# A change to a kernel

A Trainium2 kernel in Tile for eight cores. Each change is traced through the code before it is run; then its result is given, and at the end why.

## The inputs

From the reference program:

~~~python
D_MODEL = 1024
BATCH = 1
SEQ = 512
DEPTH = 1
SB_HEADS = 8
SB_HEAD_DIM = 64
SB_WIDTH = SB_HEADS * SB_HEAD_DIM
Q_BLOCK = 128
CONV_WIDTH = D_MODEL // 2
CONV_K = 3
MEM_LEN = 256
MEM_HEADS = 4
MEM_HEAD_DIM = D_MODEL // MEM_HEADS
FFN_HIDDEN = -(-8 * D_MODEL // (3 * 256)) * 256
EPS = 1e-6
IN_SPLITS = (SB_WIDTH, SB_WIDTH, SB_WIDTH, CONV_WIDTH, CONV_WIDTH, CONV_WIDTH, D_MODEL, D_MODEL)
IN_WIDTH = sum(IN_SPLITS)
kernel_name = "hybrid_stickbreak_shortconv_memxattn_swiglu"
_drawn_inputs = setup_float32
def setup_float32(seed: int = 0) -> dict:
    key = jax.random.key(0)
    ks = jax.random.split(key, 20)
    f32 = jnp.float32
    def w(k, shape, fan_in):
        return jax.random.normal(k, shape, f32) * (fan_in ** -0.5)
    def gain(k, shape):
        return 1.0 + 0.05 * jax.random.normal(k, shape, f32)
    return {
        "x": jax.random.normal(ks[0], (BATCH, SEQ, D_MODEL), f32),
        "mem": jax.random.normal(ks[1], (BATCH, MEM_LEN, D_MODEL), f32),
        "norm_mix": gain(ks[2], (DEPTH, D_MODEL)),
        "w_in": w(ks[3], (DEPTH, D_MODEL, IN_WIDTH), D_MODEL),
        "conv_w": w(ks[4], (DEPTH, CONV_K, CONV_WIDTH), CONV_K),
        "w_branch_a": w(ks[5], (DEPTH, SB_WIDTH, D_MODEL), SB_WIDTH),
        "w_branch_b": w(ks[6], (DEPTH, CONV_WIDTH, D_MODEL), CONV_WIDTH),
        "w_mix_out": w(ks[7], (DEPTH, D_MODEL, D_MODEL), D_MODEL),
        "norm_mem_q": gain(ks[8], (DEPTH, D_MODEL)),
        "norm_mem_kv": gain(ks[9], (DEPTH, D_MODEL)),
        "w_mem_q": w(ks[10], (DEPTH, D_MODEL, D_MODEL), D_MODEL),
        "w_mem_kv": w(ks[11], (DEPTH, D_MODEL, 2 * D_MODEL), D_MODEL),
        "w_mem_o": w(ks[12], (DEPTH, D_MODEL, D_MODEL), D_MODEL),
        "norm_ffn": gain(ks[13], (DEPTH, D_MODEL)),
        "w_ffn_in": w(ks[14], (DEPTH, D_MODEL, 2 * FFN_HIDDEN), D_MODEL),
        "w_ffn_out": w(ks[15], (DEPTH, FFN_HIDDEN, D_MODEL), FFN_HIDDEN),
        "norm_final": gain(ks[16], (D_MODEL,)),
    }
def setup_float32(seed=0):
    import zlib
    import numpy as np
    out = dict(_drawn_inputs(seed))
    spreads = {}
    factors = {'norm_mem_q': 8.0, 'norm_mem_kv': 8.0, 'norm_ffn': 8.0}
    for name, (base, spread) in spreads.items():
        noise = np.random.default_rng([zlib.crc32(name.encode()), seed]).standard_normal(out[name].shape)
        drawn = base * np.exp(spread * noise) if base else spread * noise
        out[name] = __import__('jax').numpy.asarray(drawn.astype(out[name].dtype))
    for name, factor in factors.items():
        out[name] = (out[name] * factor).astype(out[name].dtype)
    return out
def setup_inputs():
    return {k: jnp.asarray(v).astype(jnp.bfloat16) for k, v in setup_float32(0).items()}
~~~

## The kernel

This version passes the check below.

~~~python
from concourse import mybir
import concourse.bass as bass
from concourse.libnrt import (
    TRN2_NUM_CORES_PER_NODE as NODE,
    PhysicalAddress,
    get_dma_mask_from_physical,
    logical_to_physical_core_id,
)
AF = mybir.ActivationFunctionType
OP = mybir.AluOpType
AX = mybir.AxisListType
BF = mybir.dt.bfloat16
F16 = mybir.dt.float16
F32 = mybir.dt.float32
EPS = 1e-6
NEG = -1e30
GROUPS = [list(range(8))]
def input_shard_spec():
    eight = ("core_a", "core_b", "hbm")
    return {
        "conv_w": (None, None, eight),
        "w_mem_kv": (None, None, eight),
        "w_ffn_out": (None, eight, None),
    }
def kernel(tc, ins, outs):
    nc = tc.nc
    with tc.manual_schedule():
        body(tc, nc, ins, outs)
def body(tc, nc, ins, outs):
    x, mem, w_in = ins["x"][0], ins["mem"][0], ins["w_in"][0]
    out = outs[0][0]
    pe, dve, act, pool, sp = nc.tensor, nc.vector, nc.scalar, nc.gpsimd, nc.sync
    HALF = (slice(0, 4), slice(4, 8))
    CHUNKS = (((0, 256),), ((0, 192), (192, 64)))
    PIECES = (((0, 128),), ((0, 64), (64, 64)))
    with tc.sbuf_pool(name="sb", bufs=1) as sb, tc.psum_pool(name="ps", bufs=8) as pp:
        def T(shape, dt, name, tag=None):
            return sb.tile(shape, dt, name=name, tag=tag or name)
        def P(shape, dt, name):
            return pp.tile(shape, dt, name=name, tag="bank")
        kvR = T([128, 8, 512], F16, "kvR")
        gR = T([128, 8, 2, 64], F16, "gR")
        oyR = T([128, 8, 64], F16, "oyR")
        hfR = [T([128, 8, 4, 32], BF, f"hfR{i}") for i in range(2)] + [T([128, 8, 8, 32], BF, "hfR2")]
        r2R = T([128, 8, 64], F32, "r2R")
        rsR = [[T([128, 8, c], BF, f"rsR{g}{o}") for o, c in CHUNKS[g]] for g in range(2)]
        outR = T([128, 2, 8, 256], BF, "outR")
        vec0 = T([8, 128], BF, "vec0")
        vecs = T([35, 128], BF, "vecs")
        dve.memset(vecs[32:35, :], 0.0)
        act.preload_act_table_set("natural_log_exp_and_others")
        xn_ = T([128, 4, 1024], BF, "xn", "B")
        xn = [xn_[:, t] for t in range(4)]
        act.dma_start(out=vec0[:], in_=ins["norm_mix"][0].rearrange("(k p) -> k p", p=128))
        for t in range(4):
            (sp, act)[t // 2].dma_start(out=xn[t], in_=x[t * 128:(t + 1) * 128, :])
        pid = sp.partition_id()
        pid_pe = pe.partition_id()
        side = pid_pe // 4
        wt = [T([128, 8, 128], BF, f"wt{t}") for t in range(3)]
        w6 = w_in[:, 0:3072].rearrange("(k p) (a b c) -> p k a b c", p=128, a=2, b=3, c=512)
        def load_wt(j):
            sp.dma_start(out=wt[j][:, :, 0:64], in_=w6[:, :, 0, j, bass.ds(pid * 64, 64)])
            sp.dma_start(out=wt[j][:, :, 64:128], in_=w6[:, :, 1, j, bass.ds(pid * 64, 64)])
        load_wt(0)
        load_wt(1)
        mn = [T([128, 1024], BF, f"mn{t}", f"N{t}") for t in range(2)]
        for t in range(2):
            sp.dma_start(out=mn[t][:], in_=mem[t * 128:(t + 1) * 128, :])
        load_wt(2)
        wg = T([128, 8, 256], BF, "wg")
        sp.dma_start(out=wg[:], in_=w_in[:, bass.ds(pid * 256 + 3072, 256)].rearrange("(k p) c -> p k c", p=128))
        wkv = T([128, 8, 256], BF, "wkv", "V")
        sp.dma_start(out=wkv[:], in_=ins["w_mem_kv"][0].rearrange("(k p) c -> p k c", p=128))
        gate, paced = [], []
        def load(dst, src):
            d = sp.dma_start(out=dst, in_=src)
            if len(paced) >= 4:
                gate.append(paced[-4])
            while gate:
                tc.add_manual_dep(d.ins, gate.pop().ins.name,
                                  mybir.DependencyInfo(mybir.DependencyClass.Sync, mybir.DependencyReason.DATA),
                                  reason="paced load")
            paced.append(d)
            return d
        wab = T([128, 8, 1024], BF, "wab")
        for i in range(4):
            for lo, key in ((0, "w_branch_a"), (64, "w_branch_b")):
                load(wab[lo:lo + 64, i * 2:i * 2 + 2], ins[key][0].rearrange("(r p) c -> p r c", p=64)[:, i * 2:i * 2 + 2])
        def big(name, key, pieces=(1,) * 8):
            t = T([128, 8, 1024], BF, name)
            src = ins[key][0].rearrange("(k p) c -> p k c", p=128)
            k = 0
            for n in pieces:
                load(t[:, k:k + n], src[:, k:k + n])
                k += n
            return t
        wmix = big("wmix", "w_mix_out")
        wmq = big("wmq", "w_mem_q", (1,) * 6 + (2,))
        wmo = big("wmo", "w_mem_o")
        wfi = T([128, 8, 2, 352], BF, "wfi")
        def load_wfi(k2, js=(0, 1)):
            for j in js:
                d = load(wfi[:, k2 * 2:k2 * 2 + 2, j, :],
                     ins["w_ffn_in"][0][k2 * 256:(k2 + 1) * 256, bass.ds(pid * 352 + 2816 * j, 352)].rearrange("(k p) c -> p k c", p=128))
        load_wfi(0)
        load_wfi(1, (0,))
        idb = T([128, 128], BF, "idb")
        idh = T([128, 128], F16, "idh")
        idf = T([128, 128], F32, "idf")
        maskb = T([128, 128], BF, "maskb")
        ntri = T([128, 128], F16, "ntri")
        nones = T([128, 128], F16, "nones")
        onesb = T([128, 128], BF, "onesb")
        self32 = T([128, 128], F32, "self32")
        v4 = T([128, 4, 64], F16, "v4")
        epst = T([128, 1], F32, "epst")
        dve.memset(epst[:], EPS)
        def eye(t):
            pool.memset(t[:], 0.0)
            pool.affine_select(out=t[:], in_=t[:], compare_op=OP.not_equal, fill=1.0, base=0,
                               pattern=[[-1, 128]], channel_multiplier=1)
        eye(idb)
        for i, n in enumerate(("norm_mix", "norm_mem_q", "norm_mem_kv", "norm_ffn")):
            if i:
                pool.dma_start(out=vecs[i * 8:(i + 1) * 8, :], in_=ins[n][0].rearrange("(k p) -> k p", p=128))
        pool.memset(vecs[0:8, :], 0.0)
        pool.dma_start(out=vecs[32:35, 64:128], in_=ins["conv_w"][0])
        eye(idf)
        dve.memset(outR[:], 0.0)
        def keep_warm(n, rhs=None):
            rhs = idb[:] if rhs is None else rhs
            ps = P([128, 512], F32, "warm")
            for _ in range(n):
                pe.matmul(ps[:, 0:rhs.shape[-1]], lhsT=idb[:], rhs=rhs, start=True, stop=True)
        with tc.collective(
            replica_groups=GROUPS, sems=13,
            shared_outs=[kvR[:], gR[:], oyR[:], *[t[:] for t in hfR], r2R[:], *[t[:] for g in rsR for t in g], outR[:]],
        ) as cc:
            s_kv, s_g, s_oy, s_n, *s_q = cc.sems
            s_h, s_r, s_o = s_q[0:3], (s_q[3:4], s_q[4:6]), (s_q[6:7], s_q[7:9])
            def send(sem, dst, src, **kw):
                inc = cc.remote_dma_broadcast_einops(dst, src, remote_sem=sem, **kw)
                cc.wait_inc(sem, inc, acquire=[dst])
            last_exp = [None]
            def rsqrt(dst, src):
                act.activation(out=dst, in_=src, func=AF.Ln, bias=epst[:])
                last_exp[0] = act.activation(out=dst, in_=dst, func=AF.Exp, scale=-0.5)
            AG = dict(repeat="R P F -> S P R F")
            pool.memset(maskb[:], 0.0)
            pool.affine_select(out=maskb[:], in_=maskb[:], compare_op=OP.is_gt, fill=NEG, base=0,
                               pattern=[[1, 128]], channel_multiplier=-1)
            eye(idh)
            pool.memset(ntri[:], -1.0)
            pool.affine_select(out=ntri[:], in_=ntri[:], compare_op=OP.is_ge, fill=0.0, base=0,
                               pattern=[[-1, 128]], channel_multiplier=1)
            pool.memset(nones[:], -1.0)
            pool.memset(onesb[:], 1.0 / 1024)
            pool.tensor_tensor(out=self32[:, 0:64], in0=idf[:, 0:64], in1=idf[:, 64:128], op=OP.add)
            pool.tensor_tensor(out=self32[:, 0:32], in0=self32[:, 0:32], in1=self32[:, 32:64], op=OP.add)
            pool.tensor_scalar(out=self32[:, 0:32], in0=self32[:, 0:32], scalar1=1.0 / 1024, scalar2=None, op0=OP.mult)
            for j in range(1, 4):
                pool.tensor_copy(self32[:, j * 32:j * 32 + 32], self32[:, 0:32])
            ss = T([128, 4], F32, "ss")
            rstd = T([128, 4], F32, "rstd")
            sqd = [T([128, 1024], BF, f"sqd{i}", f"S{i}") for i in range(2)]
            def sq_act(t, c, col):
                act.activation(out=sqd[0][:, c], in_=xn[t][:, c], func=AF.Square, scale=1.0 / 32,
                               accum_out=ss[:, col:col + 1])
            def sq_dve(t, c, col):
                dve.scalar_tensor_tensor(out=sqd[1][:, c], in0=xn[t][:, c], scalar=1.0 / 1024, in1=xn[t][:, c],
                                         op0=OP.mult, op1=OP.mult, accum_out=ss[:, col:col + 1])
            ALL = slice(0, 1024)
            sq_act(0, ALL, 0)
            sq_dve(1, ALL, 1)
            sq_act(2, ALL, 2)
            keep_warm(18)
            tps = [P([128, 2, 512], BF, f"tp{i}") for i in range(4)]
            vps = P([128, 48], BF, "vps")
            gv = T([128, 35], F32, "gv")
            gm = T([128, 8], F32, "gm")
            for t in range(4):
                for k in range(8):
                    pe.transpose(tps[k // 2][:, k % 2, t * 128:(t + 1) * 128], xn[t][:, k * 128:(k + 1) * 128], idb[:])
                if t == 1:
                    pe.transpose(vps[:, 40:48], vec0[:], idb[0:8, 0:8])
                    dve.tensor_copy(gm[:], vps[:, 40:48])
            xT = T([128, 8, 512], F16, "xT", "X")
            for k in range(8):
                if k in (2, 3, 6, 7):
                    act.activation(out=xT[:, k, :], in_=tps[k // 2][:, k % 2, :], func=AF.Copy, scale=gm[:, k:k + 1])
                else:
                    dve.tensor_scalar(out=xT[:, k, :], in0=tps[k // 2][:, k % 2, :], scalar1=gm[:, k:k + 1], scalar2=None,
                                      op0=OP.mult)
            sq_dve(3, ALL, 3)
            rsqrt(rstd[:], ss[:])
            rhl = T([128, 2, 4], BF, "rhl")
            dve.tensor_copy(rhl[:, 0], rstd[:])
            dve.tensor_tensor(out=rhl[:, 1], in0=rstd[:], in1=rhl[:, 0], op=OP.subtract)
            def proj(ps, w, ks):
                for k in ks:
                    pe.matmul(ps[:], lhsT=w[:, k, :], rhs=xT[:, k, :], start=(k == 0), stop=(k == 7))
            p0 = P([128, 512], F32, "pj0")
            rbp = P([128, 512], F32, "rbp")
            proj(p0, wt[0], (0, 2, 1, 3, 4, 5, 6, 7))
            p1 = P([128, 512], F32, "pj1")
            proj(p1, wt[1], range(4))
            for t in range(4):
                for j in range(2):
                    pe.matmul(rbp[:, t * 128:(t + 1) * 128], lhsT=rhl[:, j, t:t + 1].broadcast_to([128, 128]), rhs=idb[:],
                              start=(j == 0), stop=(j == 1))
            pe.transpose(vps[:, 0:35], vecs[:], idb[0:35, 0:35])
            proj(p1, wt[1], range(4, 8))
            dve.tensor_copy(gv[:], vps[:, 0:35])
            rb = T([128, 512], F32, "rb")
            act.copy(rb[:], rbp[:])
            qu = T([128, 512], F16, "qu")
            kb_ = T([128, 512], F16, "kb")
            vc = T([128, 512], F16, "vc")
            dve.tensor_tensor(out=qu[:], in0=p0[:], in1=rb[:], op=OP.mult)
            dve.scalar_tensor_tensor(out=kb_[:], in0=p1[:], scalar=0.125, in1=rb[:], op0=OP.mult, op1=OP.mult)
            mss = T([128, 2], F32, "mss")
            mrs = T([128, 2], F32, "mrs")
            for t in range(2):
                act.activation(out=sqd[0][:], in_=mn[t][:], func=AF.Square, scale=1.0 / 32, accum_out=mss[:, t:t + 1])
            H = slice(64, 128)
            dg = T([128, 3, 64], BF, "dg")
            for j in range(3):
                pool.tensor_scalar(out=dg[H, j, :], in0=idb[H, 64:128], scalar1=gv[H, 32 + j:33 + j], scalar2=8.0,
                                   op0=OP.mult, op1=OP.mult)
            uc = T([128, 514], F16, "uc")
            pool.memset(uc[H, 0:2], 0.0)
            p2 = P([128, 512], F32, "pj2")
            proj(p2, wt[2], range(4))
            z = {kb: P([128, 512], F32, f"z{kb}") for kb in range(4)}
            for kb in (3, 2, 1, 0):
                W = 512 - kb * 128
                pe.matmul(z[kb][:, 0:W], lhsT=kb_[0:64, kb * 128:(kb + 1) * 128], rhs=qu[0:64, kb * 128:512],
                          start=True, stop=False, skip_group_check=True)
            for kb in (3, 2, 1, 0):
                pe.matmul(z[kb][:, 0:128], lhsT=idb[:], rhs=maskb[:], start=False, stop=True, skip_group_check=True)
            proj(p2, wt[2], range(4, 8))
            pool.tensor_copy(qu[0:64, :], rb[0:64, :])
            vc = T([128, 512], F16, "vc")
            vtp = P([128, 4, 128], F16, "vtp")
            spl = T([128, 4, 512], F16, "spl", "SPL")
            wT = T([128, 4, 512], F16, "wT")
            az = T([128, 4, 512], F32, "az", "A")
            WD = {kb: 512 - kb * 128 for kb in range(4)}
            def clamp(kb):
                dve.tensor_scalar(out=az[:, kb, 0:WD[kb]], in0=z[kb][:, 0:WD[kb]], scalar1=40.0, scalar2=None, op0=OP.min)
            def e_ln(kb):
                act.activation(out=az[:, kb, 0:WD[kb]], in_=az[:, kb, 0:WD[kb]], func=AF.Exp)
                act.activation(out=az[:, kb, 0:WD[kb]], in_=az[:, kb, 0:WD[kb]], func=AF.Ln, bias=1.0)
            def splus(kb):
                dve.scalar_tensor_tensor(out=spl[:, kb, 0:WD[kb]], in0=z[kb][:, 0:WD[kb]], scalar=0.0,
                                         in1=az[:, kb, 0:WD[kb]], op0=OP.add, op1=OP.max)
            def suffix(kb):
                for k2 in range(3, kb - 1, -1):
                    off = (k2 - kb) * 128
                    pe.matmul(z[kb][:, off:WD[kb]], lhsT=(ntri if k2 == kb else nones)[:], rhs=spl[:, k2, 0:WD[k2]],
                              start=False, stop=(k2 == kb), skip_group_check=True)
            def wexp(kb):
                act.activation(out=wT[:, kb, 0:WD[kb]], in_=z[kb][:, 0:WD[kb]], func=AF.Exp)
            def av(kb):
                pe.matmul(op_[0:64, kb * 128:512], lhsT=v4[:, kb, :], rhs=wT[:, kb, 0:WD[kb]], start=(kb == 3),
                          stop=(kb == 0), skip_group_check=True)
            gl = T([128, 8, 2, 64], F16, "gl")
            def gevac(j):
                return dve.tensor_tensor(out=gl[:, :, j, :], in0=pg[j][:].rearrange("p (s i) -> p s i", s=8),
                                  in1=rb[:].rearrange("p (s i) -> p s i", s=8), op=OP.mult)
            oy = T([128, 512], F16, "oy")
            pg = [P([128, 512], F32, "pg0"), None]
            wg_ = [wg[:, :, 0:128], wg[:, :, 128:256]]
            clamp(3)
            clamp(2)
            e_ln(3)
            clamp(1)
            splus(3)
            clamp(0)
            e_ln(2)
            splus(2)
            dve.tensor_tensor(out=vc[:], in0=p2[:], in1=qu[:], op=OP.mult)
            pool.tensor_tensor(out=uc[H, 2:514], in0=vc[H, :], in1=rb[H, :], op=OP.mult)
            e_ln(1)
            suffix(3)
            proj(pg[0], wg_[0], range(4))
            for t in range(4):
                pe.transpose(vtp[:, t, :], vc[:, t * 128:(t + 1) * 128], idh[:])
            dve.tensor_copy(v4[:], vtp[:, :, 0:64])
            splus(1)
            suffix(2)
            e_ln(0)
            wexp(3)
            wexp(2)
            suffix(1)
            op_ = P([128, 512], F32, "op_")
            av(3)
            av(2)
            splus(0)
            wexp(1)
            suffix(0)
            wexp(0)
            yp = P([128, 512], F32, "yp")
            for j in range(3):
                pe.matmul(yp[H, :], lhsT=dg[H, j, :], rhs=uc[H, j:j + 512], start=(j == 0), stop=(j == 2))
            av(1)
            dve.tensor_tensor(out=oy[H, :], in0=yp[H, :], in1=kb_[H, :], op=OP.mult)
            av(0)
            proj(pg[0], wg_[0], range(4, 8))
            pg[1] = P([128, 512], F32, "pg1")
            proj(pg[1], wg_[1], range(8))
            AB = T([128, 2, 8, 256], F16, "AB", "mT")
            for i in range(2):
                pool.tensor_copy(AB[:, 0, i * 4:i * 4 + 4, :], wkv[:, i * 4:i * 4 + 4, :])
            rsqrt(mrs[:], mss[:])
            dgm = T([128, 2, 128], F16, "dgm")
            for t in range(2):
                pool.tensor_scalar(out=dgm[:, t, :], in0=idb[:], scalar1=mrs[:, t:t + 1], scalar2=None, op0=OP.mult)
            act.copy(oy[0:64, :], op_[0:64, :])
            act.preload_act_table_set("sigmoid_and_others")
            send(s_oy, oyR[:], oy[:].rearrange("p (s i) -> p s i", s=8), rearrange="R P S F -> S P R F")
            gevac(0)
            gevac(1)
            send(s_g, gR[:].rearrange("p r a i -> p r (a i)"), gl[:].rearrange("p s a i -> p s (a i)"),
                 rearrange="R P S F -> S P R F")
            for k2 in range(4):
                mtp = P([128, 2, 256], F32, f"mtp{k2}")
                for kk in range(2):
                    k = k2 * 2 + kk
                    for t in range(2):
                        pe.matmul(mtp[:, kk, t * 128:(t + 1) * 128], lhsT=mn[t][:, k * 128:(k + 1) * 128],
                                  rhs=dgm[:, t, :], start=True, stop=True, skip_group_check=True)
                for kk in range(2):
                    k = k2 * 2 + kk
                    if k2 % 2 == 0:
                        act.activation(out=AB[:, 1, k, :], in_=mtp[:, kk, :], func=AF.Copy, scale=gv[:, 16 + k:17 + k])
                    else:
                        dve.tensor_scalar(out=AB[:, 1, k, :], in0=mtp[:, kk, :], scalar1=gv[:, 16 + k:17 + k], scalar2=None,
                                          op0=OP.mult)
            xoT = T([128, 8, 64], BF, "xoT")
            xop = P([128, 8, 64], F32, "xop")
            for k in range(8):
                pe.matmul(xop[:, k, :], lhsT=xn_[:, bass.ds(pid_pe // 2, 1), k * 128:(k + 1) * 128].rearrange("p a c -> p (a c)"),
                          rhs=idb[:, bass.ds((pid_pe % 2) * 64, 64)], start=(k == 0), stop=(k == 7), skip_group_check=True)
            sg = T([128, 2, 8, 64], F32, "sg", "SPL")
            act.copy(xoT[:], xop[:])
            pa = [P([128, 4, 64], F32, f"pa{i}") for i in range(2)]
            pb = [P([128, 4, 64], F32, f"pb{i}") for i in range(2)]
            for m in range(8):
                for r in range(8):
                    for lo, ps in ((0, pa[m // 4]), (64, pb[m // 4])):
                        pe.matmul(ps[:, m % 4, :], lhsT=wab[lo:lo + 64, r, m * 128:(m + 1) * 128],
                                  rhs=oyR[lo:lo + 64, r, :], start=(m % 4 == 0 and r == 0), stop=(m % 4 == 3 and r == 7),
                                  skip_group_check=True)
            for i in range(2):
                for j in range(2):
                    act.activation(out=sg[:, j, HALF[i]], func=AF.Sigmoid,
                                   in_=gR[:, j * 4:(j + 1) * 4].rearrange("p r m i -> p (r m) i")[:, HALF[i]])
            kvp = [P([128, 256], F32, f"kvp{t}") for t in range(2)]
            opnd = [AB[:, bass.ds(i, 1)].rearrange("p a k c -> p (a k) c") for i in (side, 1 - side)]
            for t in range(2):
                for k in range(8):
                    pe.matmul(kvp[t][:], lhsT=opnd[0][:, k, t * 128:(t + 1) * 128], rhs=opnd[1][:, k, :],
                              start=(k == 0), stop=(k == 7))
            kvl = T([128, 2, 256], F16, "kvl")
            for t in range(2):
                act.copy(kvl[:, t, :], kvp[t][:])
            send(s_kv, kvR[:], kvl[:].rearrange("p a b -> p (a b)"), **AG)
            act.preload_act_table_set("natural_log_exp_and_others")
            mg = T([128, 8, 64], F16, "mg")
            ta = T([128, 8, 64], F32, "ta", "M0")
            tb = T([128, 8, 64], F32, "tb", "M1")
            for i, s in enumerate(HALF):
                dve.tensor_tensor(out=ta[:, s], in0=sg[:, 0, s], in1=pa[i][:], op=OP.mult)
                dve.tensor_tensor(out=tb[:, s], in0=sg[:, 1, s], in1=pb[i][:], op=OP.mult)
                dve.tensor_tensor(out=mg[:, s], in0=ta[:, s], in1=tb[:, s], op=OP.add)
            def dense(w, rhs, res, resI, name, mid=None, late=False):
                ps = [P([128, 4, 64], F32, f"{name}{i}") for i in range(2)]
                if res is not None:
                    for i, s in enumerate(HALF):
                        pe.matmul(ps[i][:].rearrange("p a b -> p (a b)"), lhsT=resI[:],
                                  rhs=res[:, s].rearrange("p a b -> p (a b)"), start=True, stop=False, skip_group_check=True)
                for kh in range(2):
                    if kh and mid:
                        mid()
                    for i, ks in ((0, range(kh * 4, kh * 4 + 4)), (1, range(kh * 4, kh * 4 + 4))) if kh < 1 or not late else (
                            (0, (4, 5, 6)), (1, (4, 5, 6)), (0, (7,)), (1, (7,))):
                        for k in ks:
                            for m in range(4):
                                pe.matmul(ps[i][:, m, :], lhsT=w[:, k, (i * 4 + m) * 128:(i * 4 + m + 1) * 128],
                                          rhs=rhs[:, k, :], start=(res is None and k == 0 and m == 0),
                                          stop=(k == 7 and m == 3), skip_group_check=True)
                return ps
            def gbc(g, i):
                return gv[:, g * 8 + i * 4:g * 8 + i * 4 + 4].unsqueeze(2).broadcast_to([128, 4, 64])
            def norm_in(ps, g, xg, name, then=None):
                sq = T([128, 8, 64], BF, name + "q")
                for i, s in enumerate(HALF):
                    done = dve.tensor_tensor(out=xg[:, s], in0=ps[i][:], in1=gbc(g, i), op=OP.mult)
                    if then:
                        then(i, s, done)
                    act.activation(out=sq[:, s], in_=ps[i][:], func=AF.Square)
                return sq
            def rms(sq, name):
                sp_ = P([128, 64], F32, name + "p")
                for k in range(8):
                    pe.matmul(sp_[:], lhsT=onesb[:], rhs=sq[:, k, :], start=(k == 0), stop=(k == 7))
                r = T([128, 64], F32, name + "r")
                rsqrt(r[:], sp_[:])
                return r
            x1p = dense(wmix, mg, xoT, idb, "x1p")
            x1g = T([128, 8, 64], F16, "x1g")
            x1h = T([128, 8, 64], F16, "x1h")
            sq1 = norm_in(x1p, 1, x1g, "st1")
            r1 = []
            qp = dense(wmq, x1g, None, None, "qp", mid=lambda: r1.append(rms(sq1, "st1")))
            r1 = r1[0][:].unsqueeze(1).broadcast_to([128, 4, 64])
            for i, s in enumerate(HALF):
                act.copy(x1h[:, s], x1p[i][:])
            mq = T([128, 8, 64], F16, "mq")
            for i, s in enumerate(HALF):
                dve.tensor_tensor(out=mq[:, s], in0=qp[i][:], in1=r1, op=OP.mult)
            sc = [P([128, 256], F32, f"sc{hl}") for hl in range(2)]
            for hl in range(2):
                for hh in range(2):
                    for dt in range(2):
                        c = (hh * 2 + hl) * 2 + dt
                        pe.matmul(sc[hl][hh * 64:(hh + 1) * 64, :], lhsT=mq[:, c, :],
                                  rhs=kvR[:, hh * 2 + hl, dt * 256:(dt + 1) * 256],
                                  start=(dt == 0), stop=(dt == 1), skip_group_check=True)
            nmx = T([128, 2], F32, "nmx")
            pr = T([128, 2, 256], F16, "pr")
            den = T([128, 2], F32, "den")
            rden = T([128, 2], F32, "rden")
            ptp = [P([128, 2, 128], F16, f"ptp{hl}") for hl in range(2)]
            pT = T([128, 4, 128], F16, "pT")
            for hl in range(2):
                dve.tensor_reduce(out=nmx[:, hl:hl + 1], in_=sc[hl][:], axis=AX.X, op=OP.max)
                dve.tensor_scalar(out=nmx[:, hl:hl + 1], in0=nmx[:, hl:hl + 1], scalar1=-1.0 / 16, scalar2=None, op0=OP.mult)
            keep_warm(4, wab[:, 0, 0:512])
            for hl in range(2):
                act.activation(out=pr[:, hl, :], in_=sc[hl][:], func=AF.Exp, scale=1.0 / 16, bias=nmx[:, hl:hl + 1],
                               accum_out=den[:, hl:hl + 1])
                dve.reciprocal(rden[:, hl:hl + 1], den[:, hl:hl + 1])
                dve.tensor_scalar(out=pr[:, hl, :], in0=pr[:, hl, :], scalar1=rden[:, hl:hl + 1], scalar2=None, op0=OP.mult)
            for hl in range(2):
                for kt in range(2):
                    pe.transpose(ptp[hl][:, kt, :], pr[:, hl, kt * 128:(kt + 1) * 128], idh[:])
                if hl == 0:
                    act.copy(pT[:, 0:2], ptp[0][:])
                else:
                    dve.tensor_copy(pT[:, 2:4], ptp[1][:])
            omp = [P([128, 4, 64], F32, f"omp{hh}") for hh in range(2)]
            for hl in range(2):
                for hh in range(2):
                    for dt in range(2):
                        c = hl * 2 + dt
                        for kt in range(2):
                            pe.matmul(omp[hh][:, c, :],
                                      lhsT=kvR[:, 4 + hh * 2 + hl, kt * 256 + dt * 128:kt * 256 + (dt + 1) * 128],
                                      rhs=pT[:, hl * 2 + kt, hh * 64:(hh + 1) * 64], start=(c == 0 and kt == 0),
                                      stop=(c == 3 and kt == 1), skip_group_check=True)
            om = T([128, 8, 64], F16, "om")
            dve.tensor_copy(om[:, 0:4], omp[0][:])
            act.copy(om[:, 4:8], omp[1][:])
            x2p = dense(wmo, om, x1h, idh, "x2p", mid=lambda: keep_warm(2, wab[:, 0, 0:512]), late=True)
            x2h = T([128, 8, 64], F16, "x2h")
            hf = T([128, 2, 8, 32], BF, "hf")
            sq2 = T([128, 8, 64], BF, "st2q")
            def rows_out(g, i):
                s = HALF[i]
                return dve.tensor_tensor(out=hf[:, g, s, :], in0=x2p[i][:, :, g * 32:(g + 1) * 32],
                                         in1=gv[:, 24 + i * 4:28 + i * 4].unsqueeze(2).broadcast_to([128, 4, 32]), op=OP.mult)
            for i, s in enumerate(HALF):
                done = rows_out(0, i)
                send(s_h[i], hfR[i][:].rearrange("p r k i -> p r (k i)"), hf[:, 0, s].rearrange("p k i -> p (k i)"), **AG)
                if i == 0:
                    gate[:] = [done]
                    load_wfi(1, (1,))
            for i, s in enumerate(HALF):
                act.activation(out=sq2[:, s], in_=x2p[i][:], func=AF.Square)
            r2 = rms(sq2, "st2")
            send(s_n, r2R[:], r2[:], **AG)
            load_wfi(2)
            ahead = paced[-1]
            load_wfi(3)
            for i in range(2):
                done = rows_out(1, i)
                if i == 0:
                    tc.add_manual_dep(done.ins, ahead.ins.name,
                                      mybir.DependencyInfo(mybir.DependencyClass.Sync, mybir.DependencyReason.DATA),
                                      reason="paced rows")
            send(s_h[2], hfR[2][:].rearrange("p r k i -> p r (k i)"), hf[:, 1].rearrange("p k i -> p (k i)"), **AG)
            wfo = T([128, 3, 1024], BF, "wfo", "X")
            wfo_d = ins["w_ffn_out"][0]
            load(wfo[:, 0:2], wfo_d[0:256, :].rearrange("(k p) c -> p k c", p=128))
            load(wfo[0:96, 2], wfo_d[256:352, :])
            gfin = T([128, 256], BF, "gfin")
            for q in range(4):
                load(gfin[q * 32:(q + 1) * 32, :],
                     ins["norm_final"][q * 256:(q + 1) * 256].unsqueeze(0).broadcast_to([32, 256]))
            for i, s in enumerate(HALF):
                act.copy(x2h[:, s], x2p[i][:])
            act.preload_act_table_set("silu_and_others")
            keep_warm(3, wab[:, 0, 0:512])
            hh = T([128, 2, 3, 256], BF, "hh", "V")
            gu_ = [T([128, 3, 2, 256], F32, f"gu{g}", "BA"[g]) for g in range(2)]
            xr = T([128, 2, 256], F16, "xr")
            rsl_ = T([128, 2, 2048], BF, "rsl", "mT")
            rsl = [[rsl_[:, g, 8 * o:8 * (o + c)].rearrange("p (s c) -> p s c", s=8) for o, c in CHUNKS[g]] for g in range(2)]
            x3g = T([128, 2, 256], F32, "x3g", "S1")
            sq3 = T([128, 256], BF, "sq3", "N0")
            ss3 = T([128, 2, 2], F32, "ss3")
            r3 = T([128, 2], F32, "r3")
            yo = T([128, 2, 256], BF, "yo", "N1")
            fp, fo = {}, {}
            def ffn_mm(g, mt, ks):
                M = 128 if mt < 2 else 96
                if 0 in ks:
                    fp[mt] = P([128, 2, 256], F32, f"fp{mt}")
                for j in range(2):
                    for k in ks:
                        pe.matmul(fp[mt][0:M, j, :], lhsT=wfi[:, k, j, mt * 128:mt * 128 + M],
                                  rhs=hfR[2][:, :, k, :] if g else hfR[k // 4][:, :, k % 4, :],
                                  start=(k == 0 and j == 0), stop=(k == 7 and j == 1), skip_group_check=True)
            def ffn_act(g, mt):
                M = 128 if mt < 2 else 96
                rr = r2R[0:M, :, g * 32:(g + 1) * 32]
                for j in range(2):
                    dve.tensor_tensor(out=gu_[g][0:M, mt, j, :].rearrange("p (r i) -> p r i", r=8),
                                      in0=fp[mt][0:M, j, :].rearrange("p (r i) -> p r i", r=8), in1=rr, op=OP.mult)
                act.activation(out=gu_[g][0:M, mt, 0, :], in_=gu_[g][0:M, mt, 0, :], func=AF.Silu)
                dve.tensor_tensor(out=hh[0:M, g, mt, :], in0=gu_[g][0:M, mt, 0, :], in1=gu_[g][0:M, mt, 1, :], op=OP.mult)
            def ffn_out(g, ci, s0, S, kts):
                o, c = CHUNKS[g][ci]
                if 0 in kts:
                    fo[ci, s0] = P([128, S, c], F32, "fo")
                ps = fo[ci, s0]
                for si_ in range(S):
                    s = s0 + si_
                    for kt in kts:
                        K = 128 if kt < 2 else 96
                        for q in range(4):
                            pe.matmul(ps[q * 32:(q + 1) * 32, si_, :], lhsT=hh[0:K, g, kt, s * 32:(s + 1) * 32],
                                      rhs=wfo[0:K, kt, q * 256 + o:q * 256 + o + c],
                                      start=(si_ == 0 and kt == 0), stop=(si_ == S - 1 and kt == 2), skip_group_check=True)
            def fo_evac(g, ci, s0, S, eng):
                (dve.tensor_copy if eng else act.copy)(rsl[g][ci][:, s0:s0 + S], fo[ci, s0][:])
            def rs_send(g, ci):
                send(s_r[g][ci], rsR[g][ci][:], rsl[g][ci], rearrange="R P S F -> S P R F")
            def finish_rows(g, pieces):
                phys = [[logical_to_physical_core_id(lg, par, trn_type="TRN2") for lg in range(NODE)] for par in range(2)]
                for arm in tc.SwitchCoreId([mybir.EngineType.Pool], n=2 * NODE):
                    lg = arm.logical
                    first = lg - lg % 8
                    chip = phys[arm.node_id_4 & 1][first:first + 8]
                    masks = [get_dma_mask_from_physical(c, chip[0]) for c in chip]
                    pa0 = PhysicalAddress.from_phys(chip[0])
                    for sem, (p, n) in zip(s_o[g], pieces):
                        cc.remote_dma(outR[p:p + n, g, lg % 8, :], yo[p:p + n, g, :], remote_sem=sem, pid=pa0.pnc,
                                      routing_id=pa0.rid, dma_engine_mask=masks[lg % 8])
                    if lg % 8 == 0:
                        total = sum(bin(m).count("1") for m in masks)
                        for sem, (p, n) in zip(s_o[g], pieces):
                            cc.wait_inc(sem, total, acquire=[outR[p:p + n, g]])
                ov = out.rearrange("(r g i) (q c) -> g q i r c", r=8, g=2, q=4)
                for p, n in pieces:
                    for q in range(p // 32, (p + n) // 32):
                        sp.dma_start(out=ov[g, q], in_=outR[q * 32:(q + 1) * 32, g])
            def rms_rows(g, n):
                ssp = P([128, 2], F32, "ssp")
                for j in range(n):
                    pe.matmul(ssp[:, 0:1], lhsT=self32[:], rhs=ss3[:, g, j:j + 1], start=(j == 0), stop=(j == n - 1))
                rsqrt(r3[:, g:g + 1], ssp[:, 0:1])
            for k2 in range(4):
                for mt in range(3):
                    ffn_mm(0, mt, (k2 * 2, k2 * 2 + 1))
                    if k2 == 3:
                        ffn_act(0, mt)
            xrp = P([128, 2, 256], F16, "xrp")
            for g in range(2):
                for k in range(8):
                    pe.transpose(xrp[(k // 2) * 32:(k // 2 + 1) * 32, g, (k % 2) * 128:(k % 2 + 1) * 128],
                                 x2h[:, k, g * 32:(g + 1) * 32], idh[:])
            act.copy(xr[:], xrp[:])
            ffn_mm(1, 0, range(8))
            ffn_act(1, 0)
            for s0 in (0, 2, 4, 6):
                ffn_out(0, 0, s0, 2, (0, 1, 2))
                fo_evac(0, 0, s0, 2, s0 % 4 == 0)
            rs_send(0, 0)
            ffn_mm(1, 1, range(8))
            ffn_act(1, 1)
            ffn_mm(1, 2, range(8))
            t4 = T([128, 4, 256], F32, "t4", "SPL")
            t2 = T([128, 2, 256], F32, "t2", "M0")
            t1 = T([128, 256], F32, "t1", "M1")
            r = rsR[0][0]
            dve.tensor_tensor(out=t4[:], in0=r[:, 0:4], in1=r[:, 4:8], op=OP.add)
            dve.tensor_tensor(out=t2[:], in0=t4[:, 0:2], in1=t4[:, 2:4], op=OP.add)
            ffn_act(1, 2)
            act.preload_act_table_set("natural_log_exp_and_others")
            for s0 in (0, 2, 4, 6):
                ffn_out(1, 0, s0, 2, (0, 1))
            for s0 in (0, 2, 4, 6):
                ffn_out(1, 0, s0, 2, (2,))
                fo_evac(1, 0, s0, 2, s0 < 4)
            rs_send(1, 0)
            for s0 in (0, 4):
                ffn_out(1, 1, s0, 4, (0, 1, 2))
                fo_evac(1, 1, s0, 4, s0 == 0)
            rs_send(1, 1)
            dve.tensor_tensor(out=t1[:], in0=t2[:, 0], in1=t2[:, 1], op=OP.add)
            dve.tensor_tensor(out=t1[:], in0=t1[:], in1=xr[:, 0], op=OP.add)
            act.activation(out=sq3[:], in_=t1[:], func=AF.Square, accum_out=ss3[:, 0, 0:1])
            dve.tensor_tensor(out=x3g[:, 0], in0=t1[:], in1=gfin[:], op=OP.mult)
            x3p = [P([128, c], F32, f"x3p{ci}") for ci, (o, c) in enumerate(CHUNKS[1])]
            for ci, (o, c) in enumerate(CHUNKS[1]):
                pe.matmul(x3p[ci][:], lhsT=idh[:], rhs=xr[:, 1, o:o + c], start=True, stop=False, skip_group_check=True)
            rms_rows(0, 1)
            act.activation(out=yo[:, 0], in_=x3g[:, 0], func=AF.Copy, scale=r3[:, 0:1])
            finish_rows(0, PIECES[0])
            for ci, (o, c) in enumerate(CHUNKS[1]):
                for r in range(8):
                    pe.matmul(x3p[ci][:], lhsT=idb[:], rhs=rsR[1][ci][:, r, :], start=False, stop=(r == 7), skip_group_check=True)
                act.activation(out=sq3[:, o:o + c], in_=x3p[ci][:], func=AF.Square, accum_out=ss3[:, 1, ci:ci + 1])
                dve.tensor_tensor(out=x3g[:, 1, o:o + c], in0=x3p[ci][:], in1=gfin[:, o:o + c], op=OP.mult)
            rms_rows(1, 2)
            dve.tensor_scalar(out=yo[:, 1], in0=x3g[:, 1], scalar1=r3[:, 1:2], scalar2=None, op0=OP.mult)
            finish_rows(1, PIECES[1])
~~~

## The check

Each version is built for the chip and then run in the instruction-level simulator with its race detector on. The run must end, and the outputs must be finite and agree with the reference within bounds. A version can fail by a data race, a semaphore race, a deadlock, NaN or inf, wrong values, a read of memory that it has not written, or a refusal by the build. The simulator fills memory that was never written with NaN and refuses most reads of bytes that still belong to an earlier tile. Tile gives a tile its slot at its first write; tiles of one tag take their slots in the order in which the code first writes them, while other ready work may be reordered; a deadlock over slots is found when the kernel is built. The race detector takes semaphore waits and drains, with what follows from them, as order. Queue order serves between TensorE's matmuls and transposes, except in the row-tile case below; on another engine it does not order a compute instruction's write after an earlier compute instruction's read, whatever the distance. It also counts as data races, when nothing orders them, two engines on one PSUM bank and 32-partition quadrant, reads included; two matmuls from different row tiles of one tiling mode into one bank and quadrant; and two Pool instructions in which different Q7 cores both read or both write the same 16 partitions, the cores being counted from each operand's start partition. A wait on an engine's compute instruction covers its earlier compute instructions. Most reads of SBUF or PSUM bytes last written under another tensor's name are refused, padding included.

## Change 1, to the kernel above

~~~diff
--- before.py
+++ after.py
@@ -492,19 +492,27 @@
                                       mybir.DependencyInfo(mybir.DependencyClass.Sync, mybir.DependencyReason.DATA),
                                       reason="paced rows")
             send(s_h[2], hfR[2][:].rearrange("p r k i -> p r (k i)"), hf[:, 1].rearrange("p k i -> p (k i)"), **AG)
-            wfo = T([128, 3, 1024], BF, "wfo", "X")
+            wfo = T([128, 4, 1024], BF, "wfo", "X")
             wfo_d = ins["w_ffn_out"][0]
+            gate[:] = [done]
             load(wfo[:, 0:2], wfo_d[0:256, :].rearrange("(k p) c -> p k c", p=128))
-            load(wfo[0:96, 2], wfo_d[256:352, :])
+            for n, kt, o in ((64, 2, 256), (32, 3, 320)):
+                for p in range(0, 128, n):
+                    sp.dma_start(out=wfo[p:p + n, kt], in_=wfo_d[o:o + n, :])
+            r2A = T([128, 2, 192], F32, "r2A", "S0")
+            for n, o, m in ((64, 0, 4), (32, 128, 2)):
+                for i in range(128 // n):
+                    pool.tensor_copy(r2A[i * n:(i + 1) * n, :, o:o + 32 * m].rearrange("p g (r i) -> p g r i", r=m),
+                                     r2R[i * n:(i + 1) * n, i * m:(i + 1) * m, :].rearrange("p r (g i) -> p g r i", g=2))
             gfin = T([128, 256], BF, "gfin")
             for q in range(4):
-                load(gfin[q * 32:(q + 1) * 32, :],
-                     ins["norm_final"][q * 256:(q + 1) * 256].unsqueeze(0).broadcast_to([32, 256]))
+                sp.dma_start(out=gfin[q * 32:(q + 1) * 32, :],
+                             in_=ins["norm_final"][q * 256:(q + 1) * 256].unsqueeze(0).broadcast_to([32, 256]))
             for i, s in enumerate(HALF):
                 act.copy(x2h[:, s], x2p[i][:])
             act.preload_act_table_set("silu_and_others")
             keep_warm(3, wab[:, 0, 0:512])
-            hh = T([128, 2, 3, 256], BF, "hh", "V")
+            hh = T([128, 2, 704], BF, "hh", "V")
             gu_ = [T([128, 3, 2, 256], F32, f"gu{g}", "BA"[g]) for g in range(2)]
             xr = T([128, 2, 256], F16, "xr")
             rsl_ = T([128, 2, 2048], BF, "rsl", "mT")
@@ -515,38 +523,62 @@
             r3 = T([128, 2], F32, "r3")
             yo = T([128, 2, 256], BF, "yo", "N1")
             fp, fo = {}, {}
+            def rows(g, k, r, n):
+                t, kk = (hfR[2], k) if g else (hfR[k // 4], k % 4)
+                return t[:, r:r + n, kk, :]
             def ffn_mm(g, mt, ks):
-                M = 128 if mt < 2 else 96
                 if 0 in ks:
                     fp[mt] = P([128, 2, 256], F32, f"fp{mt}")
                 for j in range(2):
                     for k in ks:
-                        pe.matmul(fp[mt][0:M, j, :], lhsT=wfi[:, k, j, mt * 128:mt * 128 + M],
-                                  rhs=hfR[2][:, :, k, :] if g else hfR[k // 4][:, :, k % 4, :],
-                                  start=(k == 0 and j == 0), stop=(k == 7 and j == 1), skip_group_check=True)
+                        f = dict(start=(k == 0 and j == 0), stop=(k == 7 and j == 1), skip_group_check=True)
+                        if mt < 2:
+                            pe.matmul(fp[mt][:, j, :], lhsT=wfi[:, k, j, mt * 128:(mt + 1) * 128], rhs=rows(g, k, 0, 8), **f)
+                            continue
+                        for h in range(2):
+                            pe.matmul(fp[2][h * 64:(h + 1) * 64, j, 0:128], lhsT=wfi[:, k, j, 256:320],
+                                      rhs=rows(g, k, h * 4, 4), **f)
+                        f["start"] = False
+                        for q in range(4):
+                            pe.matmul(fp[2][q * 32:(q + 1) * 32, j, 128:192], lhsT=wfi[:, k, j, 320:352],
+                                      rhs=rows(g, k, q * 2, 2), **f)
             def ffn_act(g, mt):
-                M = 128 if mt < 2 else 96
-                rr = r2R[0:M, :, g * 32:(g + 1) * 32]
+                w, rr = (256, r2R[:, :, g * 32:(g + 1) * 32]) if mt < 2 else (192, r2A[:, g])
+                v = lambda a: a.rearrange("p (r i) -> p r i", r=8) if mt < 2 else a
                 for j in range(2):
-                    dve.tensor_tensor(out=gu_[g][0:M, mt, j, :].rearrange("p (r i) -> p r i", r=8),
-                                      in0=fp[mt][0:M, j, :].rearrange("p (r i) -> p r i", r=8), in1=rr, op=OP.mult)
-                act.activation(out=gu_[g][0:M, mt, 0, :], in_=gu_[g][0:M, mt, 0, :], func=AF.Silu)
-                dve.tensor_tensor(out=hh[0:M, g, mt, :], in0=gu_[g][0:M, mt, 0, :], in1=gu_[g][0:M, mt, 1, :], op=OP.mult)
-            def ffn_out(g, ci, s0, S, kts):
+                    dve.tensor_tensor(out=v(gu_[g][:, mt, j, 0:w]), in0=v(fp[mt][:, j, 0:w]), in1=rr, op=OP.mult)
+                act.activation(out=gu_[g][:, mt, 0, 0:w], in_=gu_[g][:, mt, 0, 0:w], func=AF.Silu)
+                dve.tensor_tensor(out=hh[:, g, mt * 256:mt * 256 + w], in0=gu_[g][:, mt, 0, 0:w], in1=gu_[g][:, mt, 1, 0:w],
+                                  op=OP.mult)
+            PAIRS = (((0, 4), (2, 6)), ((1, 5), (3, 7)))
+            QUADS = (((0, 2, 4, 6),), ((1, 3, 5, 7),))
+            def ffn_out(g, ci, banks, kts):
                 o, c = CHUNKS[g][ci]
+                def mm(s, q, lo, n, h, kt, **f):
+                    ranks = next(b for b in banks if s in b)
+                    i = ranks.index(s)
+                    pe.matmul(fo[ci, ranks][q * 32:(q + 1) * 32, i, :], lhsT=hh[lo:lo + n, g, h:h + 32],
+                              rhs=wfo[lo:lo + n, kt, q * 256 + o:q * 256 + o + c],
+                              start=(i == 0 and kt == 0), stop=(i == len(ranks) - 1 and kt == 3), skip_group_check=True)
                 if 0 in kts:
-                    fo[ci, s0] = P([128, S, c], F32, "fo")
-                ps = fo[ci, s0]
-                for si_ in range(S):
-                    s = s0 + si_
-                    for kt in kts:
-                        K = 128 if kt < 2 else 96
+                    for ranks in banks:
+                        fo[ci, ranks] = P([128, len(ranks), c], F32, "fo")
+                        for s in ranks:
+                            for kt in range(2):
+                                for q in range(4):
+                                    mm(s, q, 0, 128, kt * 256 + s * 32, kt)
+                if 2 in kts:
+                    for s0 in sorted(s for b in banks for s in b if s < 4):
                         for q in range(4):
-                            pe.matmul(ps[q * 32:(q + 1) * 32, si_, :], lhsT=hh[0:K, g, kt, s * 32:(s + 1) * 32],
-                                      rhs=wfo[0:K, kt, q * 256 + o:q * 256 + o + c],
-                                      start=(si_ == 0 and kt == 0), stop=(si_ == S - 1 and kt == 2), skip_group_check=True)
-            def fo_evac(g, ci, s0, S, eng):
-                (dve.tensor_copy if eng else act.copy)(rsl[g][ci][:, s0:s0 + S], fo[ci, s0][:])
+                            for s in (s0, s0 + 4):
+                                mm(s, q, s // 4 * 64, 64, 512 + s % 4 * 32, 2)
+                    for q in range(4):
+                        for s in sorted(s for b in banks for s in b):
+                            mm(s, q, s // 2 * 32, 32, 640 + s % 2 * 32, 3)
+            def fo_evac(g, ci, ranks, eng):
+                d = ranks[1] - ranks[0]
+                (dve.tensor_copy if eng else act.copy)(
+                    rsl[g][ci].rearrange("p (a s) c -> p s a c", s=d)[:, ranks[0]], fo[ci, ranks][:])
             def rs_send(g, ci):
                 send(s_r[g][ci], rsR[g][ci][:], rsl[g][ci], rearrange="R P S F -> S P R F")
             def finish_rows(g, pieces):
@@ -586,9 +618,10 @@
             act.copy(xr[:], xrp[:])
             ffn_mm(1, 0, range(8))
             ffn_act(1, 0)
-            for s0 in (0, 2, 4, 6):
-                ffn_out(0, 0, s0, 2, (0, 1, 2))
-                fo_evac(0, 0, s0, 2, s0 % 4 == 0)
+            for banks in PAIRS:
+                ffn_out(0, 0, banks, (0, 1, 2))
+                for i in range(2):
+                    fo_evac(0, 0, banks[i], i)
             rs_send(0, 0)
             ffn_mm(1, 1, range(8))
             ffn_act(1, 1)
@@ -598,18 +631,19 @@
             t1 = T([128, 256], F32, "t1", "M1")
             r = rsR[0][0]
             dve.tensor_tensor(out=t4[:], in0=r[:, 0:4], in1=r[:, 4:8], op=OP.add)
+            ffn_act(1, 2)
             dve.tensor_tensor(out=t2[:], in0=t4[:, 0:2], in1=t4[:, 2:4], op=OP.add)
-            ffn_act(1, 2)
             act.preload_act_table_set("natural_log_exp_and_others")
-            for s0 in (0, 2, 4, 6):
-                ffn_out(1, 0, s0, 2, (0, 1))
-            for s0 in (0, 2, 4, 6):
-                ffn_out(1, 0, s0, 2, (2,))
-                fo_evac(1, 0, s0, 2, s0 < 4)
+            for banks in PAIRS:
+                ffn_out(1, 0, banks, (0, 1))
+            for j, banks in enumerate(PAIRS):
+                ffn_out(1, 0, banks, (2,))
+                for i in range(2):
+                    fo_evac(1, 0, banks[i], i or not j)
             rs_send(1, 0)
-            for s0 in (0, 4):
-                ffn_out(1, 1, s0, 4, (0, 1, 2))
-                fo_evac(1, 1, s0, 4, s0 == 0)
+            for i, banks in enumerate(QUADS):
+                ffn_out(1, 1, banks, (0, 1, 2))
+                fo_evac(1, 1, banks[0], i)
             rs_send(1, 1)
             dve.tensor_tensor(out=t1[:], in0=t2[:, 0], in1=t2[:, 1], op=OP.add)
             dve.tensor_tensor(out=t1[:], in0=t1[:], in1=xr[:, 0], op=OP.add)
~~~

### Trace

1. The hunks in order.
   - Hunk 1, `wfo`: shape goes from [128,3,1024] to [128,4,1024] on tag "X". `gate[:] = [done]` is set. Rows 256:320 are loaded twice, at partitions 0 and 64 of slot 2. Rows 320:352 are loaded four times, into slot 3.
   - `r2A` is new on tag "S0", filled by six Pool copies from `r2R`. The `gfin` loads lose their pacing. `hh` becomes [128,2,704].
   - Hunk 2, `ffn_mm`: the 96-column tail is split into 64 and 32 columns, placed in PSUM by rank. `ffn_act` handles width 192. `ffn_out` uses `PAIRS`/`QUADS` banks and K=64 and K=32 matmuls. `fo_evac` gets a strided destination.
   - Hunks 3 and 4: the calling loops, plus `ffn_act(1, 2)` moved ahead of the `t2` add.

2. `wfo` sizes. `xT` on tag "X" is 8*512*2 = 8192 bytes, and the new `wfo` is 4*1024*2 = 8192 bytes, so the slot does not grow. Slot 2 is written at p=0 and p=64, n=64. Slot 3 is written at p=0, 32, 64, 96, n=32. All 128 partitions of every slot are written under this name before use. Rows 256+64 = 320 and 320+32 = 352 match the shard. `load` empties `gate`, which holds `done` and `paced[-4]`; both are earlier instructions, so no cycle arises here.

3. `r2A`. It needs 2*192*4 = 1536 bytes, and `sqd0` on "S0" has 2048. For n=64: i=0 fills partitions 0:64, columns 0:128, from ranks 0:4; i=1 fills 64:128 from ranks 4:8. For n=32: i=0..3 fill columns 128:192 from ranks 2i and 2i+1. All 192 columns are covered on all partitions. Inputs and outputs are in SBUF, so Pool may use them.
   Question: do the six copies keep one Q7 core per partition block? The check counts cores from each operand's start. The copy at start 0, n=64 gives partitions 32:48 to core 2. The copy at start 32, n=32 gives the same partitions to core 0. Both read `r2R` there: ranks 0:4 and ranks 2:4, so the bytes of ranks 2 and 3 are shared. They also write disjoint columns of `r2A` in those partitions. The Trainium skill's GPSIMD page says consecutive Pool instructions are not a barrier between cores. No line between the copies waits: two reads carry no dependency, and the written columns are disjoint. This meets the listed condition on Pool pairs and remains open as a probable race.

4. `ffn_mm`, mt=2. For k=0, j=0: h=0 writes partitions 0:64, columns 0:128, with start, clearing those two quadrants; h=1 does the same for 64:128. Then q=0..3 write columns 128:192 with start False onto cleared bits, so they overwrite. For j=1 the columns are again clear and the first matmul overwrites. A middle trip, k=4, accumulates. K is 128 throughout, so there is one row tile, and the different column tiles take different quadrants. Values land as h*64 partitions, (r%4)*32 columns, and q*32 partitions, 128+(r%2)*32 columns. The layout of `r2A` agrees with this.

5. `ffn_act`. For mt=2, w=192, and `gu_` reads only 0:192, all written. `hh` columns 512:704 are written, total 704. The `v` lambda leaves 2-D operands of equal shape. This closes.

6. `ffn_out` indices. For s=5, kt=2: lo=64, column 512+32, which is rank 5 in the upper half. For kt=3: lo=64, column 640+32, which is rank 5 in quadrant 2. `wfo[lo:lo+n]` holds the same weight rows there. Values are right in intent. Bank sizes: 2*256*4 = 2048, 2*192*4 = 1536 and 4*64*4 = 1024 bytes, each within one bank. Start is only at i=0, kt=0, per quadrant q; rank i=1 then finds clear bits in other columns.

7. Row tiles in `ffn_out`. The first call has `banks = ((0, 4), (2, 6))`, kts (0,1,2). The kt=0,1 matmuls use K=128. Then `for s0 in sorted(...)` yields 0 and 2. For s0=0, q=0 the inner loop `for s in (s0, s0 + 4)` issues:
   - s=0: lo=0, n=64, into `fo[ci,(0,4)][0:32, 0, :]`;
   - s=4: lo=64, n=64, into `fo[ci,(0,4)][0:32, 1, :]`.
   Both are K=64, M=32, so one tiling mode. Their row tiles are 0 and 64, the bank is the same, and so is quadrant 0. Question: do the disjoint columns i=0 and i=1 save it? The Trainium skill's PSUM page says different row tiles may not access one bank at once, and two such writes into one bank and quadrant raise a collision; the rule goes by bank and quadrant, not address. Does anything order them? They are adjacent on the TensorE queue with no wait for the first matmul, and TensorE queue order is stated not to serve across row tiles. Tile adds queue order only for this pair. The pair stays unordered.

8. Contrast inside the kernel: the `wab` loop, which also alternates lo=0 and lo=64, sends them to `pa[m // 4]` and `pb[m // 4]`, two separate banks. The new pairing (s, s+4) instead puts the two halves in one.

9. The K=32 step repeats it. For q=0 the order is s=0 (lo 0, bank (0,4)), s=2 (lo 32, bank (2,6)), s=4 (lo 64, bank (0,4)), s=6 (lo 96, bank (2,6)). Ranks 0 and 4 share bank and quadrant again with only one other matmul between. The last call, `QUADS[1]` = (1,3,5,7), puts row tiles 0, 32, 64 and 96 all in one bank and quadrant.

10. `fo_evac`. For (2,6), d=4, "(a s)" with s=4 and index 2 gives ranks 2 and 6. For (1,3,5,7), d=2, index 1 gives 1, 3, 5, 7. All eight ranks of `rsl` are written before `rs_send`. Moving `ffn_act(1, 2)` up frees `fp[2]` sooner; the slot order stays feasible.

11. Weighing. Arithmetic, layout and sizes agree, and no wait is lost. The fault certain on every schedule is the pair s=0, s=4 in one `fo` bank and quadrant from row tiles 0 and 64. The Pool copies on `r2R` are a second, probable fault of the same kind. The forecast is that the race detector will report a data race.

Verdict before the run: it fails with a data race (chance of passing: 6 in 100).

### Result

The version failed with a data race.

~~~text
concourse.bass_interp.WorkerRaceCondition: Worker process crashed during simulation: 2 (exit code 1), 3 (exit code 1), 4 (exit code 1), 5 (exit code 1), 7 (exit code 1)
Worker 2 raised bass_rust.PsumBankConflict: PSUM bank conflict (core 1): PE WRITE(fo_1217) and the earlier PE WRITE(fo_1217) both use PSUM bank 1, partitions 0-31, and nothing orders them: the earlier instruction is PE instruction #1478 and engine PE is only synchronized with PE instructions through #1348. PSUM collision: two Tensor Engine matmuls from different row tiles (stationary operands at SBUF partitions 0 and 64, tiling mode 64x32) write the same PSUM bank quadrant (partitions 0-31 and 0-31) without ordering. The PE array runs different row tiles of one tiling mode concurrently; on trn [cut]
Prior Instruction I-1251 :  PE Matmult wait:S[DMAHW7_88]>=112 out=[dt.float32@fo_1217_set:[[512, 32], [1, 256]]] in=[dt.bfloat16@wfo_998_set+2048:[[4096, 64], [1, 256]], dt.bfloat16@hh_1025_set+512:[[1408, 64], [1, 32]]] start_tensor_calc=False stop_tensor_calc=False tile_size=(64, 32) tile_position=(0, 0) ldweights=False  layer=timed_kernel
Current Instruction I-1252 :  PE Matmult wait:S[DMAHW0_88]>=128 out=[dt.float32@fo_1217_set+256:[[512, 32], [1, 256]]] in=[dt.bfloat16@wfo_998_set+264192:[[4096, 64], [1, 256]], dt.bfloat16@hh_1025_set+90624:[[1408, 64], [1, 32]]] start_tensor_calc=False stop_tensor_calc=False tile_size=(64, 32) tile_position=(64, 0) ldweights=False  layer=timed_kernel
Prior Instruction Traceback:
File "kernel.py", line 28, in kernel
body(tc, nc, ins, outs)
File "kernel.py", line 622, in body
ffn_out(0, 0, banks, (0, 1, 2))
File "kernel.py", line 574, in ffn_out
mm(s, q, s // 4 * 64, 64, 512 + s % 4 * 32, 2)
File "kernel.py", li
~~~

## Trying a fix

Steps 7 and 9 found it: I-1251 and I-1252 are ranks 0 and 4 of `PAIRS`, mode 64x32, row tiles 0 and 64, both in `fo_1217`, partitions 0-31. Each bank needs ranks of one row tile at K=64 and K=32; `QUADS` needs the same split.

~~~diff
--- before.py
+++ after.py
@@ -551,6 +551,5 @@
                 dve.tensor_tensor(out=hh[:, g, mt * 256:mt * 256 + w], in0=gu_[g][:, mt, 0, 0:w], in1=gu_[g][:, mt, 1, 0:w],
                                   op=OP.mult)
-            PAIRS = (((0, 4), (2, 6)), ((1, 5), (3, 7)))
-            QUADS = (((0, 2, 4, 6),), ((1, 3, 5, 7),))
+            PAIRS = (((0, 1), (4, 5)), ((2, 3), (6, 7)))
             def ffn_out(g, ci, banks, kts):
                 o, c = CHUNKS[g][ci]
@@ -577,7 +576,6 @@
                             mm(s, q, s // 2 * 32, 32, 640 + s % 2 * 32, 3)
             def fo_evac(g, ci, ranks, eng):
-                d = ranks[1] - ranks[0]
                 (dve.tensor_copy if eng else act.copy)(
-                    rsl[g][ci].rearrange("p (a s) c -> p s a c", s=d)[:, ranks[0]], fo[ci, ranks][:])
+                    rsl[g][ci][:, ranks[0]:ranks[0] + len(ranks)], fo[ci, ranks][:])
             def rs_send(g, ci):
                 send(s_r[g][ci], rsR[g][ci][:], rsl[g][ci], rearrange="R P S F -> S P R F")
@@ -642,7 +640,8 @@
                     fo_evac(1, 0, banks[i], i or not j)
             rs_send(1, 0)
-            for i, banks in enumerate(QUADS):
+            for banks in PAIRS:
                 ffn_out(1, 1, banks, (0, 1, 2))
-                fo_evac(1, 1, banks[0], i)
+                for i in range(2):
+                    fo_evac(1, 1, banks[i], i)
             rs_send(1, 1)
             dve.tensor_tensor(out=t1[:], in0=t2[:, 0], in1=t2[:, 1], op=OP.add)
~~~

Ranks 2a and 2a+1 share `lo` at K=64 and at K=32, so no bank quadrant gets two row tiles of one mode. Chunk 1 now takes four `fo` banks instead of two; with the four of chunk 0 that is eight of eight, and their evacuations come earlier in the code. Step 3's Pool copies remain a risk, but they feed the `hh` that I-1251 reads and drew no report before it. A pass is likely. Chance of passing: 86 in 100.

The patched version passed the check.

The patched version passed in the simulator and was not run on a chip. The patch cures the fault: each `fo` bank now holds two ranks that share a row tile at K=64 and at K=32. It gives up part of the packing: a K=32 step meets row tiles 0 and 64, or 32 and 96, where the failing version put all four into one call. The hunks were only run together.

## Why change 1 failed

The rule that decides goes by bank and 32-partition quadrant: two matmuls from different row tiles of one tiling mode may not write one without an order between them. The Trainium skill's PSUM page gives it, and disjoint columns or TensorE queue order do not lift it. The fault is real on a chip: that page records error 1004 for such writes at 4 or more fp32 columns, and chunk 0 of group 0 writes 256. The lines that change 1 replaced used K=128 or 96 from partition 0, one row tile.

The trace in hindsight. Step 7 decided it: it named the pair, the row tiles, the bank and the quadrant.

Step 3 ended with the `r2A` copies as "a probable race", repeated in step 11 as "a second, probable fault of the same kind". The patched version keeps those six copies untouched and the checker raised no race, so that forecast was wrong for the checker. The core count itself holds: partitions 32:48 go to core 2 from start 0 and to core 0 from start 32. What ordered the copies, likely a wait that Tile adds, is not printed; step 3 rested on the absence of a printed wait.

Step 9's K=32 collisions come after the pair that the printed message reports; the same rule covers them, and the patched version separates those ranks too.

Step 11's "no wait is lost" was too broad: the `gfin` loads and the tail loads of `wfo` moved from `load` to `sp.dma_start`, which drops their pacing dependency. The patched version keeps this and passes, so it was not a fault.

To carry over. When a contraction is done by K=64 or K=32 matmuls whose operands start at different partitions, list for each PSUM bank and quadrant the row tiles that write it; disjoint columns and TensorE queue order do not separate two row tiles of one tiling mode.
